# A change to a kernel

A Trainium2 kernel in raw Bass. Each change is traced through the code before it is run; then its result is given, and at the end why.

## The inputs

From the reference program:

~~~python
D_MODEL = 1024
BATCH = 1
SEQ = 512
DEPTH = 1
MIX_WIDTH = D_MODEL
DA_HEADS = 4
DA_QK_DIM = 64
DA_V_DIM = 2 * DA_QK_DIM
DA_WIDTH = DA_HEADS * DA_V_DIM
RET_HEADS = 4
RET_QK_DIM = 64
RET_V_DIM = 2 * RET_QK_DIM
RET_WIDTH = RET_HEADS * RET_V_DIM
Q_BLOCK = 128
RET_CHUNK = 128
EPS = 1e-6
DA_Q_COLS = DA_HEADS * 2 * DA_QK_DIM
DA_K_COLS = DA_HEADS * 2 * DA_QK_DIM
DA_V_COLS = DA_WIDTH
DA_G_COLS = DA_WIDTH
RET_Q_COLS = RET_HEADS * RET_QK_DIM
RET_K_COLS = RET_HEADS * RET_QK_DIM
RET_V_COLS = RET_WIDTH
RET_G_COLS = RET_WIDTH
IN_WIDTH = DA_Q_COLS + DA_K_COLS + DA_V_COLS + DA_G_COLS + RET_Q_COLS + RET_K_COLS + RET_V_COLS + RET_G_COLS
CONV_WIDTH = D_MODEL
CONV_K = 3
N_Q_HEADS = 16
N_KV_HEADS = 4
HEAD_DIM = 64
ATTN_WIDTH = N_Q_HEADS * HEAD_DIM
KV_WIDTH = N_KV_HEADS * HEAD_DIM
WINDOW = 128
BLOCK = 128
N_BRANCHES = 2
NEG_INF = -1e30
IN_COLS = sum(IN_SIZES)
SPLIT_POINTS = tuple(int(c) for c in np.cumsum(IN_SIZES)[:-1])
_drawn_inputs = setup_inputs
def setup_inputs(seed=0):
    out = dict(first_inputs(seed))
    for name, value in second_inputs(seed + 1).items():
        if name != "x":
            out[name + "_2"] = value
    return out
def setup_inputs(seed=0):
    import zlib
    import numpy as np
    out = dict(_drawn_inputs(seed))
    spreads = {}
    factors = {'norm_w': 3.102,
     'q_norm_w': 8.0,
     'k_norm_w': 8.0,
     'lambda_q1': 64.0,
     'lambda_q2': 3.71,
     'lambda_k2': 5.695,
     'subln_w': 8.0,
     'q_norm_g_2': 39.417,
     'k_norm_g_2': 33.595,
     'sinks_2': 64.0,
     'gate_b_2': 64.0,
     'norm_g_2': 3.589}
    for name, (base, spread) in spreads.items():
        noise = np.random.default_rng([zlib.crc32(name.encode()), seed]).standard_normal(out[name].shape)
        drawn = base * np.exp(spread * noise) if base else spread * noise
        out[name] = __import__('jax').numpy.asarray(drawn.astype(out[name].dtype))
    for name, factor in factors.items():
        out[name] = (out[name] * factor).astype(out[name].dtype)
    return out
~~~

## The kernel

This version passes the check below. Parts that the changes do not touch are left out, as marked.

~~~python
from contextlib import ExitStack
import concourse.bass as bass
from concourse import mybir
F32 = mybir.dt.float32
F32R = mybir.dt.float32r
I32 = mybir.dt.int32
ALU = mybir.AluOpType
ACT = mybir.ActivationFunctionType
AXX = mybir.AxisListType.X
P = 128
S = 512
ST = S // P
D = 1024
KC = D // P
EPS = 1e-6
LAMBDA_INIT = 0.8 - 0.6
HD = 64
QK_SCALE = HD ** -0.5
DA_HEADS = 4
RET_HEADS = 4
KV_HEADS = 4
GROUP = 4
TAB = (2 * ST - 1) * P
CENTRE = (ST - 1) * P
BIG = 1e30
R_GATE = 3 * KC
R_KW = R_GATE + 2 * KC
ROWS = R_KW + 5
SLOTS = 4
SPLIT_AHEAD = 3
RSQRT_SEED = 0x5F3759DF
NAT, TRA = "natural", "transposed"
(U_K, U_Q, U_V, U_RQK, U_RV, U_GA, U_GR, U_O0, U_O1, U_KV, U_Q20, U_Q21, U_Z0, U_Z1) = range(14)
U_CONV = 14
U_GATE_A = U_CONV + KC
U_GATE_B = U_GATE_A + KC // 2
U_OUT = U_GATE_B + KC // 2
UNITS = U_OUT + 2
PIECES = 4 * UNITS
CV, CB, CC, CZ, Q2, K2, Z2, G2 = 0, 1024, 2048, 3072, 4096, 5120, 5632, 6656
def unit_columns(u):
    if u < U_CONV:
        return [
            (NAT, [("w_in", 512)]), (NAT, [("w_in", 0)]), (NAT, [("w_in", 1024)]),
            (NAT, [("w_in", 2048)]), (NAT, [("w_in", 2560)]),
            (TRA, [("w_in", 1536 + P * j) for j in range(4)]), (TRA, [("w_in", 3072 + P * j) for j in range(4)]),
            (NAT, [("w_out", 0)]), (NAT, [("w_out", 512)]),
            (NAT, [("w_in_2", K2)]), (NAT, [("w_in_2", Q2)]), (NAT, [("w_in_2", Q2 + 512)]),
            (TRA, [("w_in_2", Z2 + P * j) for j in range(4)]),
            (TRA, [("w_in_2", Z2 + 512 + P * j) for j in range(4)])][u]
    if u < U_GATE_A:
        t = u - U_CONV
        return TRA, [("w_in_2", c + P * t) for c in (CV, CC, CB, CZ)]
    if u < U_OUT:
        t = 2 * ((u - U_GATE_A) % (KC // 2))
        gate, other = (G2, "w_conv_out_2") if u < U_GATE_B else (G2 + D, "w_attn_out_2")
        return TRA, [("w_in_2", gate + P * t), (other, P * t), ("w_in_2", gate + P * t + P), (other, P * t + P)]
    return NAT, [("w_out_2", 512 * (u - U_OUT))]
UNIT = [unit_columns(u) for u in range(UNITS)]
NATURAL_BEFORE = [sum(UNIT[v][0] == NAT for v in range(u)) for u in range(UNITS)]
DA_STEPS = DA_HEADS * ST
WIN_STEPS = ST * KV_HEADS
DA_FIRST = 4 * U_RQK
RET_FIRST = DA_STEPS + 6
RET_NORMS = (RET_FIRST + 3, RET_FIRST + 5, RET_FIRST + 9, RET_FIRST + 11)
WIN_FIRST = 4 * U_Z0 + 5
XD_HOOKS = (7, 8, 9, 10, 15, 16, 17, 18)
TURNS = [("KT", U_Q, 0, 3), ("QT", U_V, 0, 4), ("KT2", U_Q20, 0, 3), ("QT2", U_Q21, 0, 3), ("QT2", U_Z0, 4, 4)]
# ... lines 69 to 94 left out
    for kind, unit, first, later in TURNS:
# ... lines 96 to 152 left out
def tiles_wait(n, half):
    k, phase = divmod(2 * (n - WIN_FIRST) + half, 3)
    return half == 1 and 0 <= k < WIN_STEPS + 2 and phase in (0, 1)
STEPS = {(n, half): steps_after(n, half) for n in range(PIECES) for half in range(2)}
BANK_T_USERS = ("KT", "QT", "TW", "F", "KT2", "QT2", "TP")
T_USE = {}
# ... lines 159 to 162 left out
                T_USE[_step] = len(T_USE)
def tiles_done(n, half):
    u, q = divmod(n, 4)
    if UNIT[u][0] == TRA:
        return [(u, q)] if half == 1 else []
    return [(u, 2 * half), (u, 2 * half + 1)] if q == 3 else []
def build(nc, a):
    with ExitStack() as ctx:
        def sb(name, shape, dt=F32, stack=ctx):
            return stack.enter_context(nc.sbuf_tensor(name, shape, dt))
        def sem(name):
            return ctx.enter_context(nc.semaphore(name))
        w_hi = sb("w_hi", [P, SLOTS, D], F32R)
        landing = ExitStack()
        w_raw = sb("w_raw", [P, SLOTS, D], stack=landing)
        landing.close()
        w_lo = sb("w_lo", [P, SLOTS, D], F32R)
        xt_hi = sb("xt_hi", [P, KC, S], F32R)
        xt_lo = sb("xt_lo", [P, KC, S], F32R)
        ident = sb("ident", [P, P])
        mask = sb("mask", [P, 2 * P])
# ... lines 184 to 195 left out
        half_b = sb("half_b", [P, 16])
# ... lines 197 to 212 left out
        one = ExitStack()
# ... lines 214 to 243 left out
        stage = prob[:].rearrange("p a b s -> p (a b) s")
        two = ExitStack()
        x1 = sb("x1", [P, ST, D], stack=two)
        gT2 = sb("gT2", [P, KC, S], stack=two)
        yc_hi = sb("yc_hi", [P, KC, S], F32R, stack=two)
        yc_lo = sb("yc_lo", [P, KC, S], F32R, stack=two)
        th2 = sb("th2", [P, S], stack=two)
        acc = sb("acc", [P, S], stack=two)
        later = ExitStack()
        o2_hi = sb("o2_hi", [P, KC, S], F32R, stack=later)
        o2_lo = sb("o2_lo", [P, KC, S], F32R, stack=later)
        part = sb("part", [P, KC, S], stack=later)
        later.close()
        turning = ExitStack()
        k_dup = sb("k_dup", [P, ST, S], stack=turning)
# ... lines 259 to 273 left out
        ones = table[:, 1, 0:P]
        diag = (table[:, 1, P:P + S], vt[:])
        pT_hi, pT_lo = (t[:, 6:8, :].rearrange("p c (r q) -> p c r q", r=GROUP) for t in (yc_hi, yc_lo))
        def q2(h):
            if h < 8:
                return q2_stack[:, h, :].rearrange("p (s q) -> p s q", s=ST)
            return (yc_hi if h < 12 else yc_lo)[:, 2:2 + ST, (h % 4) * P:(h % 4 + 1) * P]
        def halves(c):
            return (slice(0, HD), slice(HD, P))[::1 - 2 * c]
        def two_keys(block):
            return score[:].rearrange("p b (h k) -> p h b k", h=2)[:, :, :, block * P:(block + 1) * P]
        def own_scores(rows_):
            return rows_.rearrange("p (h b) k -> p h b k", h=2)
        stage2 = prob2[:].rearrange("p a b s -> p (a b s)").rearrange("p (t s) -> p t s", t=4)
        proj = ctx.enter_context(nc.psum_tensor("proj", [P, SLOTS, S], F32))
        score = ctx.enter_context(nc.psum_tensor("score", [P, 2, S], F32))
        bank_t = ctx.enter_context(nc.psum_tensor("bank_t", [P, S], F32))
        bank_o = ctx.enter_context(nc.psum_tensor("bank_o", [P, S], F32))
        def o2_heads(rows_, odd):
            return bank_o[rows_, :].rearrange("p (c odd q) -> p c odd q", c=2, odd=2)[:, :, odd, :]
# ... lines 294 to 298 left out
        raw_landed = [sem(f"raw_landed{i}") for i in range(SLOTS)]
        hi_done = sem("hi_done")
        w_split = sem("w_split")
        piece_done = sem("piece_done")
        natural_done = sem("natural_done")
        evacuated = [sem(f"evacuated{b}") for b in range(SLOTS)]
# ... lines 305 to 337 left out
        o2_summed = sem("o2_summed")
        o2_gated = sem("o2_gated")
        o2_split = sem("o2_split"); yc_done = sem("yc_done"); merged = sem("merged")
        cv_zero = sem("cv_zero")
        act_chain = sem("act_chain"); dve_chain = sem("dve_chain"); pool_chain = sem("pool_chain")
        out_written = sem("out_written")
        def wait_tile(eng, u, j):
            if UNIT[u][0] == NAT and j < 3:
                eng.wait_ge(natural_done, 3 * NATURAL_BEFORE[u] + j + 1)
            else:
                eng.wait_ge(piece_done, 4 * u + j + 1)
        def wait_evacuated(eng, u, j):
            eng.wait_ge(evacuated[j], u + 1)
        def bank(u, j):
            return proj[:, j, :]
        turn_banks = [bank_t, bank_o]
        xt_banks = [score[:, 0, :], score[:, 1, :], bank_o[:], bank_t[:]]
        xd_banks = xt_banks[0:3]
        N_PARAMS = 18
        block = ctx.enter_context(nc.Block())
        @block.sync
        def _(sp):
            def load_piece(n):
                u, q = divmod(n, 4)
                kind, cols = UNIT[u]
                if kind == NAT:
                    w, c = cols[0]
                    src = a[w][0, 256 * q:256 * q + 256, c:c + 512].rearrange("(k p) c -> p k c", p=P)
                    dst = w_raw[:, n % SLOTS, :].rearrange("p (k c) -> p k c", k=2)
                else:
                    w, c = cols[q]
                    src = a[w][0, :, c:c + P].rearrange("(k p) c -> p k c", p=P)
                    dst = w_raw[:, n % SLOTS, :].rearrange("p (k c) -> p k c", k=KC)
                sp.dma_start(dst, src).then_inc(raw_landed[n % SLOTS], 16)
            for i in range(4):
                cols_i = slice(256 * i, 256 * i + 256)
                sp.dma_start(x_in[:, :, cols_i], a["x"][0, :, cols_i].rearrange("(s p) c -> p s c", p=P)).then_inc(x_landed[i], 16)
                load_piece(i)
            def load_parameters():
                sp.dma_start(rows[0:R_GATE, :], a["conv_w_2"][0].rearrange("k (t p) -> (k t) p", p=P)).then_inc(params, 16)
                sp.dma_start(rows[R_GATE:R_KW, :], a["gate_b_2"].rearrange("o (t p) -> (o t) p", p=P)).then_inc(params, 16)
                for i, w in enumerate(("k_norm_w", "q_norm_w", "k_norm_g_2", "q_norm_g_2")):
                    for h in range(2):
                        sp.dma_start(rows[R_KW + i:R_KW + i + 1, h * HD:(h + 1) * HD], a[w]).then_inc(params, 16)
                sp.dma_start(rows[ROWS - 1:ROWS, :], a["subln_w"]).then_inc(params, 16)
                for i, w in enumerate(("lambda_q1", "lambda_q2", "lambda_k1", "lambda_k2")):
                    sp.dma_start(lam_v[:, i, :], a[w][0, :].partition_broadcast(P)).then_inc(params, 16)
                for i, w in enumerate(("ret_decay_fwd", "ret_decay_bwd")):
                    sp.dma_start(dec[:, 4 * i:4 * i + 4], a[w][0, :].partition_broadcast(P)).then_inc(params, 16)
                sp.dma_start(sink[:], a["sinks_2"][0, :].partition_broadcast(P)).then_inc(params, 16)
            load_parameters()
            for n in range(SLOTS, PIECES):
                sp.wait_ge(piece_done, n - SLOTS + 1)
                load_piece(n)
            for h in range(2):
                for s in range(ST):
                    wait_evacuated(sp, U_OUT + h, s)
                    sp.dma_start(a["out"][0, s * P:(s + 1) * P, h * 512:(h + 1) * 512],
                                 x1[:, s, h * 512:(h + 1) * 512]).then_inc(out_written, 16)
            sp.wait_ge(out_written, 16 * 2 * ST)
        @block.gpsimd
        def _(pool):
            pool.memset(ident[:], 0.0).then_inc(pool_chain, 1)
            pool.wait_ge(pool_chain, 1)
            pool.affine_select(out=ident[:], in_=ident[:], compare_op=ALU.not_equal, fill=1.0, base=0,
                               pattern=[[-1, P]], channel_multiplier=1).then_inc(setup, 1)
            pool.iota(table[:, 0, :].bitcast(I32), pattern=[[1, TAB]], base=-CENTRE, channel_multiplier=-1).then_inc(setup, 1)
            pool.memset(mask[:], 0.0).then_inc(pool_chain, 1)
            pool.wait_ge(pool_chain, 2)
            pool.affine_select(out=mask[:], in_=mask[:], compare_op=ALU.is_ge, fill=BIG, base=P,
                               pattern=[[-1, 2 * P]], channel_multiplier=1).then_inc(pool_chain, 1)
            pool.wait_ge(pool_chain, 3)
            pool.affine_select(out=mask[:], in_=mask[:], compare_op=ALU.is_ge, fill=BIG, base=-1,
                               pattern=[[1, 2 * P]], channel_multiplier=-1).then_inc(setup_mask, 1)
            def round_piece(n):
                slot = n % SLOTS
                pool.wait_ge(raw_landed[slot], 16 * (n // SLOTS) + 16)
                if n >= SLOTS:
                    pool.wait_ge(piece_done, n - SLOTS + 1)
                pool.tensor_scalar(w_hi[:, slot, :], w_raw[:, slot, :], 1.0, 1.0, ALU.mult, ALU.mult).then_inc(hi_done, 1)
            def part_keys(m):
                blocks = [(ALU.is_ge, 0, [[0, GROUP], [1, P]], -1), (ALU.is_ge, -1, [[0, GROUP], [-1, P]], 1)]
                if m < KV_HEADS:
                    blocks = blocks[:1]
                pool.wait_ge(pT_hi_done, m + 1)
                if m:
                    pool.wait_ge(av2_done, m)
                for c, (op, base, pattern, step) in enumerate(blocks):
                    pool.affine_select(out=pT_hi[:, c, :, :], in_=pT[:, 0, :, :], compare_op=op, fill=0.0,
                                       base=base, pattern=pattern, channel_multiplier=step)
                pool.wait_ge(pT_done, m + 1)
                for c, (op, base, pattern, step) in enumerate(blocks):
                    last = pool.affine_select(out=pT_lo[:, c, :, :], in_=pT[:, 1, :, :], compare_op=op, fill=0.0,
                                              base=base, pattern=pattern, channel_multiplier=step)
                last.then_inc(pT_split, 1)
            for n in range(SLOTS - 1):
                round_piece(n)
            for n in range(PIECES):
                for half in range(2):
                    if half == 1 and n + SLOTS - 1 < PIECES:
                        round_piece(n + SLOTS - 1)
                    for kind, m in STEPS[(n, half)]:
                        if kind == "TP":
                            part_keys(m)
        @block.scalar
        def _(act):
            for b, w in enumerate(("norm_w", "norm_g_2")):
                act.dma_start(norm_rows[KC * b:KC * b + KC, :], a[w][0].rearrange("(t p) -> t p", p=P)).then_inc(norms_landed, 16)
            chain = [0]
            def done(ins):
                chain[0] += 1
                ins.then_inc(act_chain, 1)
                act.wait_ge(act_chain, chain[0])
            def take_xt(m):
                b, c = divmod(m, KC)
                act.wait_ge(xt_done, m + 1)
                if m == KC + 4:
                    act.wait_ge(ssq_done, 3 * ST)
                act.activation(x_raw[b][0][:, c, :], xt_banks[c % 4], ACT.Copy, scale=norm_cols[:, m:m + 1]).then_inc(xt_hi_done, 1)
            def row_squares(s):
                for i in range(4):
                    act.wait_ge(x_landed[i], 16)
                act.activation(sq_x[:, s, :], x_in[:, s, :], ACT.Square, accum_out=ssq[:, s:s + 1]).then_inc(ssq_done, 1)
# ... lines 461 to 466 left out
            def square(dst, src, buffers=1):
                if squares[0] >= buffers:
                    act.wait_ge(sq_used, squares[0] - buffers + 1)
                act.activation(dst, src, ACT.Square).then_inc(sq_done, 1)
                squares[0] += 1
            def distance_table(h):
                act.activation(table[:, h % 2, :], diff[:], ACT.Abs, scale=2.0 ** (-8.0 * (h + 1) / DA_HEADS)).then_inc(distance_done, 1)
            last_tanh = ()
            def take_low(m):
                act.wait_ge(av2_done, m + 1)
                if m:
                    act.wait_ge(o2_gated, m)
                for odd in range(2):
                    act.activation(o2_sum[odd * HD:(odd + 1) * HD, :, :], o2_heads(slice(HD, P), odd), ACT.Copy).then_inc(o2_low, 1)
            def take_retention(m):
                act.wait_ge(rt_done, m + 1)
                if m == 6:
                    act.wait_ge(av_done, DA_STEPS)
                dst = rkT[:, m, :] if m < 2 else q_decT[:, m - 2, :] if m < 6 else rqT[:, m - 6, :]
                act.activation(dst, score[:, m % 2, :], ACT.Copy).then_inc(rt_free, 1)
            for n in range(PIECES):
                for half in range(2):
# ... lines 489 to 491 left out
                    for u, j in tiles_done(n, half):
                        if u >= U_CONV and u < U_GATE_A and j in (1, 2):
                            continue
                        if u >= U_GATE_A and (u >= U_OUT or j % 2):
                            continue
                        wait_tile(act, u, j)
                        b = bank(u, j)
# ... lines 499 to 543 left out
                                wait_evacuated(act, u - 1, 1)
                            act.activation(vt[:], b, ACT.Copy).then_inc(evacuated[0], 1)
                        else:
                            if U_CONV < u <= U_GATE_A and last_tanh[0] < U_GATE_A:
                                act.wait_ge(yc_done, u - U_CONV)
                            elif last_tanh:
                                wait_evacuated(act, last_tanh[0], last_tanh[1] + (u >= U_GATE_A))
                            last_tanh = (u, j)
                            if u < U_GATE_A:
                                act.activation(th2[:], b, ACT.Tanh, scale=0.5).then_inc(th_done, 1)
                            else:
                                t = 2 * ((u - U_GATE_A) % (KC // 2)) + j // 2 + (KC if u >= U_GATE_B else 0)
                                act.activation(th2[:], b, ACT.Tanh, bias=half_b[:, t:t + 1], scale=0.5).then_inc(evacuated[j], 1)
                    if (n, half) in ((4 * U_K + 3, 1), (4 * U_Q + 3, 1)):
                        for j in range(ST):
                            wait_evacuated(act, n // 4, j)
                            square((sq, th)[j % 2][:], stage[:, j, :], 2)
# ... lines 561 to 670 left out
        def _(dve):
            chain = [0]
            def done(ins):
                chain[0] += 1
                ins.then_inc(dve_chain, 1)
                dve.wait_ge(dve_chain, chain[0])
# ... lines 677 to 685 left out
            def take_xt_low(m):
                b, c = divmod(m, KC)
                dve.wait_ge(xt_hi_done, m + 1)
                dve.scalar_tensor_tensor(out=x_raw[b][1][:, c, :], in0=xt_banks[c % 4], scalar=norm_cols[:, m:m + 1],
                                         in1=x_raw[b][0][:, c, :].bitcast(F32), op0=ALU.mult, op1=ALU.subtract).then_inc(xt_split, 1)
            def split_piece(n):
                slot = n % SLOTS
                dve.wait_ge(hi_done, n + 1)
                dve.tensor_tensor(w_lo[:, slot, :], w_raw[:, slot, :], w_hi[:, slot, :].bitcast(F32),
                                  ALU.subtract).then_inc(w_split, 1)
            dve.wait_ge(norms_turned, 1)
            dve.tensor_copy(norm_cols[:], bank_t[:, 0:2 * KC]).then_inc(norms_ready, 1)
# ... lines 698 to 732 left out
            def prepare_distances():
                dve.wait_ge(setup, 2)
                dve.tensor_copy(diff[:], table[:, 0, :].bitcast(I32)).then_inc(diff_done, 1)
# ... lines 736 to 745 left out
            def prepare_matrix(h):
                near = diff[:, CENTRE:CENTRE + P]
                done(dve.tensor_scalar(dmat[:, h, :], near, neg_log_b[:, h:h + 1], None, ALU.mult))
                dve.scalar_tensor_tensor(out=dmat[:, h, :], in0=near, scalar=log_g[:, h:h + 1], in1=dmat[:, h, :],
                                         op0=ALU.mult, op1=ALU.min).then_inc(decay_arg, 1)
            sums = [0]
            def head_sums(dst, buf, heads):
                sums[0] += 1
                dve.wait_ge(sq_done, sums[0])
                dve.tensor_reduce(dst, buf.rearrange("p (h d) -> p h d", h=heads), AXX, ALU.add).then_inc(sq_used, 1)
            tanhs = [KC]
            def take_tiles(n, half):
                for u, j in tiles_done(n, half):
# ... lines 759 to 793 left out
                        dve.wait_ge(th_done, tanhs[0])
                        dve.scalar_tensor_tensor(out=gT2[:, 4 * (u - U_Z0) + j, :], in0=th2[:], scalar=1.0, in1=b,
                                                 op0=ALU.add, op1=ALU.mult).then_inc(evacuated[j], 1)
                    elif u in (U_O0, U_O1, U_OUT, U_OUT + 1):
                        if (u, j) == (U_O0, 0):
                            dve.wait_ge(x_again, 16)
                        wait_tile(dve, u, j)
                        h = (u - U_O0) if u <= U_O1 else u - U_OUT
                        xh = x1[:, j, h * 512:(h + 1) * 512]
                        dve.tensor_tensor(xh, b, xh, ALU.add).then_inc(evacuated[j], 1)
                    elif U_CONV <= u < U_GATE_A:
# ... lines 805 to 827 left out
                            done(dve.scalar_tensor_tensor(out=acc[:], in0=acc[:], scalar=0.5, in1=th2[:], op0=ALU.mult, op1=ALU.mult))
                            done(dve.tensor_copy(yc_hi[:, t, :], acc[:]))
                            dve.tensor_tensor(yc_lo[:, t, :], acc[:], yc_hi[:, t, :].bitcast(F32), ALU.subtract).then_inc(yc_done, 1)
                    elif U_GATE_A <= u < U_OUT and j % 2:
                        t = 2 * ((u - U_GATE_A) % (KC // 2)) + j // 2
                        wait_evacuated(dve, u, j - 1)
                        wait_tile(dve, u, j)
                        if u >= U_GATE_B and t:
                            dve.wait_ge(merged, t)
                        dst = part[:, t, :] if u < U_GATE_B else acc[:]
                        dve.scalar_tensor_tensor(out=dst, in0=th2[:], scalar=1.0, in1=b,
                                                 op0=ALU.add, op1=ALU.mult).then_inc(evacuated[j], 1)
                        if u >= U_GATE_B:
                            wait_evacuated(dve, u, j)
                            done(dve.tensor_tensor(acc[:], acc[:], part[:, t, :], ALU.add))
                            done(dve.tensor_scalar(yc_hi[:, t, :], acc[:], 0.5, None, ALU.mult))
                            dve.scalar_tensor_tensor(out=yc_lo[:, t, :], in0=acc[:], scalar=0.5, in1=yc_hi[:, t, :].bitcast(F32),
                                                     op0=ALU.mult, op1=ALU.subtract).then_inc(merged, 1)
            def take_steps(n, half):
                for kind, m in STEPS[(n, half)]:
                    if kind == "XT":
# ... lines 849 to 1040 left out
            for n in range(PIECES):
                for half in range(2):
                    if half == 1 and n + SPLIT_AHEAD < PIECES:
                        split_piece(n + SPLIT_AHEAD)
                    if (n, half) == (4 * U_V + 2, 0):
                        prepare_distances()
                    if n < WIN_FIRST:
                        take_tiles(n, half)
# ... lines 1049 to 1056 left out
        def _(pe):
            def products(out, left, right, first, last):
                pe.matmul(out, left[0], right[0], start=first, stop=False)
                pe.matmul(out, left[0], right[1], start=False, stop=False)
                return pe.matmul(out, left[1], right[0], start=False, stop=last)
# ... lines 1062 to 1072 left out
            def quarters(t):
                return [t[:, c * P:(c + 1) * P] for c in range(4)]
# ... lines 1075 to 1223 left out
            def keep_busy(count):
                for _ in range(count):
                    pe.transpose(bank(U_K, 3)[:, 0:P], ident[:], ident[:])
# ... lines 1227 to 1231 left out
            pe.transpose(bank_t[:, 0:2 * KC], norm_rows[:], ident[0:2 * KC, 0:2 * KC]).then_inc(norms_turned, 1)
            step("XT", 1)
            keep_busy(4)
            for n in range(PIECES):
                u, q = divmod(n, 4)
                slot = n % SLOTS
                if u in (U_KV, U_Q20, U_Q21):
                    left = x_raw[1]
                elif u in (U_O0, U_O1):
                    left = (mix_hi, mix_lo)
                elif u >= U_OUT:
                    left = (yc_hi, yc_lo)
                else:
                    left = (xt_hi, xt_lo)
                if UNIT[u][0] == NAT:
# ... lines 1247 to 1266 left out
                    for e, (kk, s) in enumerate(order):
# ... lines 1268 to 1270 left out
                            pe.wait_ge(xt_split, (KC if u == U_KV else 0) + 2 * q + kk + 1)
                        if u == U_O0 and (s == 0 or q == 3):
                            pe.wait_ge(mixed, 2 * q + kk + 1)
                        if u == U_OUT and (s == 0 or q == 3):
                            pe.wait_ge(merged, 2 * q + kk + 1)
                        if e == 0:
                            pe.wait_ge(w_split, n + 1)
                        k = 2 * q + kk
# ... lines 1279 to 1287 left out
                else:
                    w = [t[:, slot, :].rearrange("p (k c) -> p k c", k=KC) for t in (w_hi, w_lo)]
                    right = left
                    if U_GATE_A <= u < U_OUT and q % 2:
                        right = (yc_hi, yc_lo) if u < U_GATE_B else (o2_hi, o2_lo)
                        if u == U_GATE_A:
                            pe.wait_ge(yc_done, KC)
# ... lines 1295 to 1304 left out
                        if k % 4 == 3:
                            for kind, m in STEPS[(n, k // 4)]:
                                step(kind, m)
_INS = ["x", "norm_w", "w_in", "q_norm_w", "k_norm_w", "lambda_q1", "lambda_k1", "lambda_q2", "lambda_k2", "subln_w",
        "ret_decay_fwd", "ret_decay_bwd", "w_out", "norm_g_2", "w_in_2", "conv_w_2", "q_norm_g_2", "k_norm_g_2",
        "sinks_2", "w_conv_out_2", "w_attn_out_2", "gate_b_2", "w_out_2"]
def kernel(**inputs):
# ... lines 1312 to 1317 left out
    for name in _INS:
        v = _np.ascontiguousarray(inputs[name])
        arrays[f"in_{name}_dram"] = v
        args[name] = nc.dram_tensor(f"in_{name}_dram", v.shape, _mybir.dt.from_np(v.dtype), kind="ExternalInput").ap()
    args["out"] = nc.dram_tensor("out_0_dram", (1, S, D), _mybir.dt.float32, kind="ExternalOutput").ap()
# ... lines 1323 to 1326 left out
~~~

## The check

Each version is built for the chip and then run in the instruction-level simulator with its race detector on. The run must end, and the outputs must be finite and agree with the reference within bounds. A version can fail by a data race, a semaphore race, a deadlock, NaN or inf, wrong values, a read of memory that it has not written, or a refusal by the build. The simulator fills memory that was never written with NaN and refuses most reads of bytes that still belong to an earlier tile.

## Change 1, to the kernel above

~~~diff
--- before.py
+++ after.py
@@ -35,8 +35,23 @@
 U_GATE_A = U_CONV + KC
 U_GATE_B = U_GATE_A + KC // 2
 U_OUT = U_GATE_B + KC // 2
-UNITS = U_OUT + 2
-PIECES = 4 * UNITS
+UNITS = U_OUT
+FINAL = 4 * U_OUT
+GB = [("gate", 0), ("gate", 4), ("out", 0), ("gate", 1), ("out", 4), ("gate", 5), ("out", 1), ("gate", 2),
+      ("out", 5), ("gate", 6), ("out", 2), ("gate", 3), ("gate", 7), ("out", 6), ("out", 3), ("out", 7)]
+MERGE_ORDER = [t for kind, t in GB if kind == "out"]
+(A11, A12, S1, S2, S4, S3, A22) = range(7)
+LEFT = [(0, 0, 0), (0, 4, 0), (1, 4, 256), (1, 0, 0), (1, 4, 0), (1, 0, 256), (0, 4, 256)]
+BANK_OF = [0, 2, 1, 3, 2, 0, 1]
+ADDS = [1, 1, 0, 3, 2, 3, 1]
+PIECES = FINAL + 2 * len(LEFT)
+RING_RAW = {A11: (0, 0), A12: (1, 0), S4: (1, 1)}
+HELD = {S1: 0, S2: 1, S3: 2, A22: 3}
+HELD_BLOCKS = [[(0, 0), (0, 1)], [(0, 0), (0, 1), (1, 1)], [(0, 1), (1, 1)], [(0, 0), (0, 1), (1, 1), (1, 0)]]
+GATHER = [(0, 1), (1, 1), (1, 2), (2, 1), (3, 1), (3, 2), (3, 3)]
+GATHER_AT = FINAL - 2
+def added(product, s, i=0):
+    return 2 * sum(ADDS[:product]) + s * ADDS[product] + i + 1
 CV, CB, CC, CZ, Q2, K2, Z2, G2 = 0, 1024, 2048, 3072, 4096, 5120, 5632, 6656
 def unit_columns(u):
     if u < U_CONV:
@@ -53,9 +68,16 @@
         return TRA, [("w_in_2", c + P * t) for c in (CV, CC, CB, CZ)]
     if u < U_OUT:
         t = 2 * ((u - U_GATE_A) % (KC // 2))
-        gate, other = (G2, "w_conv_out_2") if u < U_GATE_B else (G2 + D, "w_attn_out_2")
-        return TRA, [("w_in_2", gate + P * t), (other, P * t), ("w_in_2", gate + P * t + P), (other, P * t + P)]
-    return NAT, [("w_out_2", 512 * (u - U_OUT))]
+        if u < U_GATE_B:
+            return TRA, [("w_in_2", G2 + P * t), ("w_conv_out_2", P * t), ("w_in_2", G2 + P * t + P), ("w_conv_out_2", P * t + P)]
+        return TRA, [("w_in_2", G2 + D + P * t) if kind == "gate" else ("w_attn_out_2", P * t)
+                     for kind, t in GB[4 * (u - U_GATE_B):4 * (u - U_GATE_B) + 4]]
+def gate_tile(u, j):
+    if u < U_GATE_B:
+        return ("gate", "out")[j % 2], 2 * (u - U_GATE_A) + j // 2
+    return GB[4 * (u - U_GATE_B) + j]
+def gate_place(kind, t):
+    return divmod(4 * U_GATE_B + GB.index((kind, t)), 4)
 UNIT = [unit_columns(u) for u in range(UNITS)]
 NATURAL_BEFORE = [sum(UNIT[v][0] == NAT for v in range(u)) for u in range(UNITS)]
 DA_STEPS = DA_HEADS * ST
@@ -163,6 +185,8 @@
                 T_USE[_step] = len(T_USE)
 def tiles_done(n, half):
     u, q = divmod(n, 4)
+    if n >= FINAL:
+        return []
     if UNIT[u][0] == TRA:
         return [(u, q)] if half == 1 else []
     return [(u, 2 * half), (u, 2 * half + 1)] if q == 3 else []
@@ -177,6 +201,9 @@
         w_raw = sb("w_raw", [P, SLOTS, D], stack=landing)
         landing.close()
         w_lo = sb("w_lo", [P, SLOTS, D], F32R)
+        quarters_of_w = ExitStack()
+        quads = sb("quads", [P, 4, 4, S], stack=quarters_of_w)
+        quarters_of_w.close()
         xt_hi = sb("xt_hi", [P, KC, S], F32R)
         xt_lo = sb("xt_lo", [P, KC, S], F32R)
         ident = sb("ident", [P, P])
@@ -244,7 +271,10 @@
         stage = prob[:].rearrange("p a b s -> p (a b) s")
         two = ExitStack()
         x1 = sb("x1", [P, ST, D], stack=two)
-        gT2 = sb("gT2", [P, KC, S], stack=two)
+        gating = ExitStack()
+        gT2 = sb("gT2", [P, KC, S], stack=gating)
+        gating.close()
+        tanh_b = sb("tanh_b", [P, KC, S], stack=two)
         yc_hi = sb("yc_hi", [P, KC, S], F32R, stack=two)
         yc_lo = sb("yc_lo", [P, KC, S], F32R, stack=two)
         th2 = sb("th2", [P, S], stack=two)
@@ -252,7 +282,11 @@
         later = ExitStack()
         o2_hi = sb("o2_hi", [P, KC, S], F32R, stack=later)
         o2_lo = sb("o2_lo", [P, KC, S], F32R, stack=later)
-        part = sb("part", [P, KC, S], stack=later)
+        summing = ExitStack()
+        part = sb("part", [P, KC, S], stack=summing)
+        summing.close()
+        s_lo = sb("s_lo", [P, KC, S], F32R, stack=later)
+        s_hi = sb("s_hi", [P, KC, S], F32R, stack=later)
         later.close()
         turning = ExitStack()
         k_dup = sb("k_dup", [P, ST, S], stack=turning)
@@ -274,6 +308,16 @@
         ones = table[:, 1, 0:P]
         diag = (table[:, 1, P:P + S], vt[:])
         pT_hi, pT_lo = (t[:, 6:8, :].rearrange("p c (r q) -> p c r q", r=GROUP) for t in (yc_hi, yc_lo))
+        left_parts = ((yc_hi, yc_lo), (s_hi, s_lo))
+        def quad(i, h):
+            return quads[:, i, 2 * h:2 * h + 2, :].rearrange("p k c -> p (k c)")
+        def w_blocks(row, col):
+            return a["w_out_2"][0, 512 * row:512 * row + 512, 512 * col:512 * col + 512].rearrange("(k p) c -> p k c", p=P)
+        def raw_piece(n):
+            product, h = divmod(n - FINAL, 2)
+            if n < FINAL or product in RING_RAW:
+                return w_raw[:, n % SLOTS, :]
+            return quad(HELD[product], h)
         def q2(h):
             if h < 8:
                 return q2_stack[:, h, :].rearrange("p (s q) -> p s q", s=ST)
@@ -340,6 +384,10 @@
         o2_split = sem("o2_split"); yc_done = sem("yc_done"); merged = sem("merged")
         cv_zero = sem("cv_zero")
         act_chain = sem("act_chain"); dve_chain = sem("dve_chain"); pool_chain = sem("pool_chain")
+        quad_landed = [sem(f"quad_landed{i}") for i in range(4)]
+        gathered = [sem(f"gathered{i}") for i in range(4)]
+        s_summed = sem("s_summed"); s_hi_done = sem("s_hi_done"); s_split = sem("s_split")
+        first_tile = sem("first_tile"); p1_copied = sem("p1_copied"); x_added = sem("x_added")
         out_written = sem("out_written")
         def wait_tile(eng, u, j):
             if UNIT[u][0] == NAT and j < 3:
@@ -348,17 +396,30 @@
                 eng.wait_ge(piece_done, 4 * u + j + 1)
         def wait_evacuated(eng, u, j):
             eng.wait_ge(evacuated[j], u + 1)
+        def wait_block(eng, product, s):
+            if s == 0:
+                eng.wait_ge(first_tile, product + 1)
+            else:
+                eng.wait_ge(piece_done, FINAL + 2 * product + 2)
+        def landings(n):
+            return sum(m % SLOTS == n % SLOTS and (m < FINAL or (m - FINAL) // 2 in RING_RAW) for m in range(n + 1))
         def bank(u, j):
             return proj[:, j, :]
         turn_banks = [bank_t, bank_o]
         xt_banks = [score[:, 0, :], score[:, 1, :], bank_o[:], bank_t[:]]
         xd_banks = xt_banks[0:3]
+        block_banks = [[score[:, 0, :], score[:, 1, :]], [bank(U_OUT, 0), bank(U_OUT, 1)], [bank_t[:], bank_o[:]], [bank(U_OUT, 2), bank(U_OUT, 3)]]
         N_PARAMS = 18
         block = ctx.enter_context(nc.Block())
         @block.sync
         def _(sp):
             def load_piece(n):
                 u, q = divmod(n, 4)
+                if n >= FINAL:
+                    product, h = divmod(n - FINAL, 2)
+                    row, col = RING_RAW[product]
+                    sp.dma_start(w_raw[:, n % SLOTS, :].rearrange("p (k c) -> p k c", k=2), w_blocks(row, col)[:, 2 * h:2 * h + 2, :]).then_inc(raw_landed[n % SLOTS], 16)
+                    return
                 kind, cols = UNIT[u]
                 if kind == NAT:
                     w, c = cols[0]
@@ -387,13 +448,22 @@
                 sp.dma_start(sink[:], a["sinks_2"][0, :].partition_broadcast(P)).then_inc(params, 16)
             load_parameters()
             for n in range(SLOTS, PIECES):
+                if n >= FINAL and (n - FINAL) // 2 not in RING_RAW:
+                    continue
+                if n == FINAL:
+                    u, j = gate_place("gate", KC - 1)
+                    sp.wait_ge(piece_done, 4 * u + j + 1)
+                    for i in range(4):
+                        row, col = HELD_BLOCKS[i][0]
+                        sp.dma_start(quads[:, i, :, :], w_blocks(row, col)).then_inc(quad_landed[i], 16)
                 sp.wait_ge(piece_done, n - SLOTS + 1)
                 load_piece(n)
-            for h in range(2):
-                for s in range(ST):
-                    wait_evacuated(sp, U_OUT + h, s)
-                    sp.dma_start(a["out"][0, s * P:(s + 1) * P, h * 512:(h + 1) * 512],
-                                 x1[:, s, h * 512:(h + 1) * 512]).then_inc(out_written, 16)
+            for row, col, product, i in ((0, 0, A12, 0), (0, 1, S4, 0), (1, 1, S3, 0), (1, 0, A22, 0)):
+                for s in range(2):
+                    sp.wait_ge(x_added, added(product, s, i))
+                    t = 2 * row + s
+                    sp.dma_start(a["out"][0, t * P:(t + 1) * P, col * 512:(col + 1) * 512],
+                                 x1[:, t, col * 512:(col + 1) * 512]).then_inc(out_written, 16)
             sp.wait_ge(out_written, 16 * 2 * ST)
         @block.gpsimd
         def _(pool):
@@ -409,12 +479,24 @@
             pool.wait_ge(pool_chain, 3)
             pool.affine_select(out=mask[:], in_=mask[:], compare_op=ALU.is_ge, fill=BIG, base=-1,
                                pattern=[[1, 2 * P]], channel_multiplier=-1).then_inc(setup_mask, 1)
+            def gather(i, step):
+                row, col = HELD_BLOCKS[i][step]
+                if step == 1:
+                    pool.wait_ge(quad_landed[i], 16)
+                else:
+                    pool.wait_ge(gathered[i], 16 * (step - 1))
+                pool.dma_start(quads[:, i, :, :], w_blocks(row, col),
+                               accum_op=ALU.add).then_inc(gathered[i], 16)
             def round_piece(n):
                 slot = n % SLOTS
-                pool.wait_ge(raw_landed[slot], 16 * (n // SLOTS) + 16)
+                product = (n - FINAL) // 2
+                if n < FINAL or product in RING_RAW:
+                    pool.wait_ge(raw_landed[slot], 16 * landings(n))
+                else:
+                    pool.wait_ge(gathered[HELD[product]], 16 * (len(HELD_BLOCKS[HELD[product]]) - 1))
                 if n >= SLOTS:
                     pool.wait_ge(piece_done, n - SLOTS + 1)
-                pool.tensor_scalar(w_hi[:, slot, :], w_raw[:, slot, :], 1.0, 1.0, ALU.mult, ALU.mult).then_inc(hi_done, 1)
+                pool.tensor_scalar(w_hi[:, slot, :], raw_piece(n), 1.0, 1.0, ALU.mult, ALU.mult).then_inc(hi_done, 1)
             def part_keys(m):
                 blocks = [(ALU.is_ge, 0, [[0, GROUP], [1, P]], -1), (ALU.is_ge, -1, [[0, GROUP], [-1, P]], 1)]
                 if m < KV_HEADS:
@@ -439,6 +521,8 @@
                     for kind, m in STEPS[(n, half)]:
                         if kind == "TP":
                             part_keys(m)
+                    if half == 1 and 0 <= n - GATHER_AT < len(GATHER):
+                        gather(*GATHER[n - GATHER_AT])
         @block.scalar
         def _(act):
             for b, w in enumerate(("norm_w", "norm_g_2")):
@@ -492,7 +576,7 @@
                     for u, j in tiles_done(n, half):
                         if u >= U_CONV and u < U_GATE_A and j in (1, 2):
                             continue
-                        if u >= U_GATE_A and (u >= U_OUT or j % 2):
+                        if u >= U_GATE_A and gate_tile(u, j)[0] == "out":
                             continue
                         wait_tile(act, u, j)
                         b = bank(u, j)
@@ -544,6 +628,11 @@
                                 wait_evacuated(act, u - 1, 1)
                             act.activation(vt[:], b, ACT.Copy).then_inc(evacuated[0], 1)
                         else:
+                            if u >= U_GATE_B:
+                                t = gate_tile(u, j)[1]
+                                act.wait_ge(o2_split, KC)
+                                act.activation(tanh_b[:, t, :], b, ACT.Tanh, bias=half_b[:, KC + t:KC + t + 1], scale=0.5).then_inc(evacuated[j], 1)
+                                continue
                             if U_CONV < u <= U_GATE_A and last_tanh[0] < U_GATE_A:
                                 act.wait_ge(yc_done, u - U_CONV)
                             elif last_tanh:
@@ -552,8 +641,18 @@
                             if u < U_GATE_A:
                                 act.activation(th2[:], b, ACT.Tanh, scale=0.5).then_inc(th_done, 1)
                             else:
-                                t = 2 * ((u - U_GATE_A) % (KC // 2)) + j // 2 + (KC if u >= U_GATE_B else 0)
+                                t = gate_tile(u, j)[1]
                                 act.activation(th2[:], b, ACT.Tanh, bias=half_b[:, t:t + 1], scale=0.5).then_inc(evacuated[j], 1)
+                    if n == FINAL + 2 * A11 + 1:
+                        wait_block(act, A11, half)
+                        act.wait_ge(merged, KC)
+                        act.activation((th2, acc)[half][:], block_banks[0][half], ACT.Copy).then_inc(p1_copied, 1)
+                    for u, j in tiles_done(n, half):
+                        if u >= U_GATE_B and gate_tile(u, j)[0] == "out" and gate_tile(u, j)[1] >= 4:
+                            c = gate_tile(u, j)[1] - 4
+                            act.wait_ge(s_summed, c + 1)
+                            for t in (c, c + 4):
+                                act.activation(s_hi[:, t, :], part[:, t, :], ACT.Copy, scale=0.5).then_inc(s_hi_done, 1)
                     if (n, half) in ((4 * U_K + 3, 1), (4 * U_Q + 3, 1)):
                         for j in range(ST):
                             wait_evacuated(act, n // 4, j)
@@ -691,7 +790,7 @@
             def split_piece(n):
                 slot = n % SLOTS
                 dve.wait_ge(hi_done, n + 1)
-                dve.tensor_tensor(w_lo[:, slot, :], w_raw[:, slot, :], w_hi[:, slot, :].bitcast(F32),
+                dve.tensor_tensor(w_lo[:, slot, :], raw_piece(n), w_hi[:, slot, :].bitcast(F32),
                                   ALU.subtract).then_inc(w_split, 1)
             dve.wait_ge(norms_turned, 1)
             dve.tensor_copy(norm_cols[:], bank_t[:, 0:2 * KC]).then_inc(norms_ready, 1)
@@ -794,11 +893,11 @@
                         dve.wait_ge(th_done, tanhs[0])
                         dve.scalar_tensor_tensor(out=gT2[:, 4 * (u - U_Z0) + j, :], in0=th2[:], scalar=1.0, in1=b,
                                                  op0=ALU.add, op1=ALU.mult).then_inc(evacuated[j], 1)
-                    elif u in (U_O0, U_O1, U_OUT, U_OUT + 1):
+                    elif u in (U_O0, U_O1):
                         if (u, j) == (U_O0, 0):
                             dve.wait_ge(x_again, 16)
                         wait_tile(dve, u, j)
-                        h = (u - U_O0) if u <= U_O1 else u - U_OUT
+                        h = u - U_O0
                         xh = x1[:, j, h * 512:(h + 1) * 512]
                         dve.tensor_tensor(xh, b, xh, ALU.add).then_inc(evacuated[j], 1)
                     elif U_CONV <= u < U_GATE_A:
@@ -828,21 +927,69 @@
                             done(dve.scalar_tensor_tensor(out=acc[:], in0=acc[:], scalar=0.5, in1=th2[:], op0=ALU.mult, op1=ALU.mult))
                             done(dve.tensor_copy(yc_hi[:, t, :], acc[:]))
                             dve.tensor_tensor(yc_lo[:, t, :], acc[:], yc_hi[:, t, :].bitcast(F32), ALU.subtract).then_inc(yc_done, 1)
-                    elif U_GATE_A <= u < U_OUT and j % 2:
-                        t = 2 * ((u - U_GATE_A) % (KC // 2)) + j // 2
+                    elif U_GATE_A <= u < U_GATE_B and gate_tile(u, j)[0] == "out":
+                        t = gate_tile(u, j)[1]
                         wait_evacuated(dve, u, j - 1)
                         wait_tile(dve, u, j)
-                        if u >= U_GATE_B and t:
-                            dve.wait_ge(merged, t)
-                        dst = part[:, t, :] if u < U_GATE_B else acc[:]
-                        dve.scalar_tensor_tensor(out=dst, in0=th2[:], scalar=1.0, in1=b,
+                        dve.scalar_tensor_tensor(out=part[:, t, :], in0=th2[:], scalar=1.0, in1=b,
                                                  op0=ALU.add, op1=ALU.mult).then_inc(evacuated[j], 1)
-                        if u >= U_GATE_B:
-                            wait_evacuated(dve, u, j)
-                            done(dve.tensor_tensor(acc[:], acc[:], part[:, t, :], ALU.add))
-                            done(dve.tensor_scalar(yc_hi[:, t, :], acc[:], 0.5, None, ALU.mult))
-                            dve.scalar_tensor_tensor(out=yc_lo[:, t, :], in0=acc[:], scalar=0.5, in1=yc_hi[:, t, :].bitcast(F32),
-                                                     op0=ALU.mult, op1=ALU.subtract).then_inc(merged, 1)
+                    elif u >= U_GATE_B and gate_tile(u, j)[0] == "out":
+                        t = gate_tile(u, j)[1]
+                        wait_evacuated(dve, *gate_place("gate", t))
+                        wait_tile(dve, u, j)
+                        if MERGE_ORDER.index(t):
+                            dve.wait_ge(merged, MERGE_ORDER.index(t))
+                        dve.scalar_tensor_tensor(out=acc[:], in0=tanh_b[:, t, :], scalar=1.0, in1=b,
+                                                 op0=ALU.add, op1=ALU.mult).then_inc(evacuated[j], 1)
+                        wait_evacuated(dve, u, j)
+                        done(dve.tensor_tensor(part[:, t, :], acc[:], part[:, t, :], ALU.add))
+                        done(dve.tensor_scalar(yc_hi[:, t, :], part[:, t, :], 0.5, None, ALU.mult))
+                        dve.scalar_tensor_tensor(out=yc_lo[:, t, :], in0=part[:, t, :], scalar=0.5, in1=yc_hi[:, t, :].bitcast(F32),
+                                                 op0=ALU.mult, op1=ALU.subtract).then_inc(merged, 1)
+                        if t >= 4:
+                            left_sums(t - 4)
+            def left_sums(c):
+                m11, m21, m12, m22 = (part[:, t, r * 256:r * 256 + 256] for t in (c, c + 4) for r in range(2))
+                dve.wait_ge(merged, MERGE_ORDER.index(c + 4) + 1)
+                done(dve.tensor_tensor(m22, m22, m21, ALU.subtract))
+                done(dve.tensor_tensor(m21, m11, m21, ALU.subtract))
+                done(dve.scalar_tensor_tensor(out=m11, in0=m22, scalar=-1.0, in1=m11, op0=ALU.mult, op1=ALU.subtract))
+                dve.scalar_tensor_tensor(out=m12, in0=m12, scalar=-1.0, in1=m11, op0=ALU.mult, op1=ALU.subtract).then_inc(s_summed, 1)
+            def left_lows(c):
+                for i, t in enumerate((c, c + 4)):
+                    dve.wait_ge(s_hi_done, 2 * c + i + 1)
+                    last = dve.scalar_tensor_tensor(out=s_lo[:, t, :], in0=part[:, t, :], scalar=0.5, in1=s_hi[:, t, :].bitcast(F32),
+                                                    op0=ALU.mult, op1=ALU.subtract)
+                last.then_inc(s_split, 1)
+            def add_blocks(product, s):
+                x11, x12, x21, x22 = (x1[:, 2 * row + s, col * 512:(col + 1) * 512] for row in range(2) for col in range(2))
+                p7, p5, p2, p6 = (banks[s] for banks in block_banks)
+                p4, p3 = p5, p2
+                w, v = (th2, acc)[s][:], tanh_b[:, s, :]
+                def add(i, out, one, other, op=ALU.add):
+                    if added(product, s, i) > 1:
+                        dve.wait_ge(x_added, added(product, s, i) - 1)
+                    dve.tensor_tensor(out, one, other, op).then_inc(x_added, 1)
+                if product != S1:
+                    wait_block(dve, product, s)
+                if product == A11:
+                    dve.wait_ge(p1_copied, s + 1)
+                    add(0, x11, x11, w)
+                elif product == A12:
+                    add(0, x11, x11, p2)
+                elif product == S2:
+                    add(0, w, w, p6)
+                    add(1, v, w, p5)
+                    add(2, x12, x12, v, ALU.subtract)
+                elif product == S4:
+                    add(0, x12, x12, p3, ALU.subtract)
+                    add(1, x22, x22, v, ALU.subtract)
+                elif product == S3:
+                    add(0, x22, x22, p7, ALU.subtract)
+                    add(1, x21, x21, w)
+                    add(2, x21, x21, p7)
+                elif product == A22:
+                    add(0, x21, x21, p4)
             def take_steps(n, half):
                 for kind, m in STEPS[(n, half)]:
                     if kind == "XT":
@@ -1042,6 +1189,12 @@
                 for half in range(2):
                     if half == 1 and n + SPLIT_AHEAD < PIECES:
                         split_piece(n + SPLIT_AHEAD)
+                    if half == 0 and n > 4 * U_GATE_B and n <= FINAL:
+                        u, j = divmod(n - 1, 4)
+                        if u >= U_GATE_B and gate_tile(u, j)[0] == "out" and gate_tile(u, j)[1] >= 4:
+                            left_lows(gate_tile(u, j)[1] - 4)
+                    if n >= FINAL and (n - FINAL) % 2:
+                        add_blocks((n - FINAL) // 2, half)
                     if (n, half) == (4 * U_V + 2, 0):
                         prepare_distances()
                     if n < WIN_FIRST:
@@ -1232,15 +1385,13 @@
             pe.transpose(bank_t[:, 0:2 * KC], norm_rows[:], ident[0:2 * KC, 0:2 * KC]).then_inc(norms_turned, 1)
             step("XT", 1)
             keep_busy(4)
-            for n in range(PIECES):
+            for n in range(FINAL):
                 u, q = divmod(n, 4)
                 slot = n % SLOTS
                 if u in (U_KV, U_Q20, U_Q21):
                     left = x_raw[1]
                 elif u in (U_O0, U_O1):
                     left = (mix_hi, mix_lo)
-                elif u >= U_OUT:
-                    left = (yc_hi, yc_lo)
                 else:
                     left = (xt_hi, xt_lo)
                 if UNIT[u][0] == NAT:
@@ -1271,8 +1422,6 @@
                             pe.wait_ge(xt_split, (KC if u == U_KV else 0) + 2 * q + kk + 1)
                         if u == U_O0 and (s == 0 or q == 3):
                             pe.wait_ge(mixed, 2 * q + kk + 1)
-                        if u == U_OUT and (s == 0 or q == 3):
-                            pe.wait_ge(merged, 2 * q + kk + 1)
                         if e == 0:
                             pe.wait_ge(w_split, n + 1)
                         k = 2 * q + kk
@@ -1288,7 +1437,7 @@
                 else:
                     w = [t[:, slot, :].rearrange("p (k c) -> p k c", k=KC) for t in (w_hi, w_lo)]
                     right = left
-                    if U_GATE_A <= u < U_OUT and q % 2:
+                    if u >= U_GATE_A and gate_tile(u, q)[0] == "out":
                         right = (yc_hi, yc_lo) if u < U_GATE_B else (o2_hi, o2_lo)
                         if u == U_GATE_A:
                             pe.wait_ge(yc_done, KC)
@@ -1305,6 +1454,35 @@
                         if k % 4 == 3:
                             for kind, m in STEPS[(n, k // 4)]:
                                 step(kind, m)
+            for n in range(FINAL, PIECES):
+                slot = n % SLOTS
+                product, h = divmod(n - FINAL, 2)
+                source, chunk, token = LEFT[product]
+                if n == FINAL:
+                    pe.wait_ge(score2_read, WIN_STEPS)
+                w = [t[:, slot, :].rearrange("p (k c) -> p k c", k=2) for t in (w_hi, w_lo)]
+                pe.wait_ge(w_split, n + 1)
+                for e, (kk, s) in enumerate([(kk, s) for kk in range(2) for s in range(2)] if h == 0 else [(kk, s) for s in range(2) for kk in range(2)]):
+                    k = 2 * h + kk
+                    if product in (A11, A12) and s == 0:
+                        pe.wait_ge(merged, MERGE_ORDER.index(chunk + k) + 1)
+                    if product == S1 and s == 0:
+                        pe.wait_ge(s_split, k + 1)
+                    if k == 0:
+                        if product == A12:
+                            pe.wait_ge((pT_split, o2_summed)[s], (WIN_STEPS, 2 * WIN_STEPS)[s])
+                        elif product == S1:
+                            wait_evacuated(pe, U_OUT - 1, s)
+                        elif product == S2:
+                            wait_evacuated(pe, U_OUT - 1, 2 + s)
+                        elif product in (S4, S3, A22):
+                            pe.wait_ge(x_added, added({S4: A12, S3: S2, A22: S2}[product], s, int(product == A22)))
+                    last = products(block_banks[BANK_OF[product]][s], [t[:, chunk + k, token + s * P:token + (s + 1) * P] for t in left_parts[source]],
+                                    [t[:, kk, :] for t in w], k == 0, k == 3)
+                    if e == 3:
+                        last.then_inc(piece_done, 1)
+                    elif h == 1 and e == 1:
+                        last.then_inc(first_tile, 1)
 _INS = ["x", "norm_w", "w_in", "q_norm_w", "k_norm_w", "lambda_q1", "lambda_k1", "lambda_q2", "lambda_k2", "subln_w",
         "ret_decay_fwd", "ret_decay_bwd", "w_out", "norm_g_2", "w_in_2", "conv_w_2", "q_norm_g_2", "k_norm_g_2",
         "sinks_2", "w_conv_out_2", "w_attn_out_2", "gate_b_2", "w_out_2"]
~~~

### Trace

1. Hunks in order.
 - Constants: `UNITS = 30`, `FINAL = 120`, `PIECES = 134`, with tables `GB`, `LEFT`, `BANK_OF`, `ADDS`, `HELD`, `GATHER`.
 - Gate-B columns follow `GB`; `tiles_done` is empty from n = 120.
 - SBUF: `quads` (32 KiB) overlays `xt_hi`/`xt_lo`, `tanh_b` overlays `gT2`, `s_lo` overlays `part`, and `s_hi` is new (16 KiB).
 - Fourteen semaphores; `block_banks` pairs the eight PSUM banks.
 - Sync: ring loads, four quad loads, output stores gated by `x_added`.
 - Pool: `gather` accumulate DMAs; `round_piece` sources.
 - ACT: `tanh_b`, `s_hi`, the copy of product 1.
 - DVE: merge, `left_sums`, `left_lows`, `add_blocks`.
 - PE: output loop replaced by seven products of two pieces.

2. Is the algebra right? With `part` blocks A11, A21 (tile c) and A12, A22 (tile c+4), `left_sums` gives m22 = A22−A21, m21 = A11−A21, m11 = A21−A22−A11, m12 = A11+A22−A12−A21. `LEFT` places these under S1, S3, S2, S4. The held right sides are B11+B12, B11+B12+B22, B12+B22 and all four blocks.
 w = P1+P6 = (A21−A22)(B11+B12+B22) − A11(B12+B22).
 v = w+P5 = (A21−A22)B22 − A11(B12+B22).
 x12 −v −P3 adds A11B12+A12B22. x22 −v −P7 adds A21B12+A22B22. x21 +w+P7+P4 adds A21B11+A22B21. x11 takes P1+P2. All four are correct. The 0.5 sits in both `yc_*` and `s_*`.

3. Do bank names match? `p7, p5, p2, p6` unpacks pairs 0 to 3. `BANK_OF = [0,2,1,3,2,0,1]` puts P1/P7 on 0, P5/P4 on 1, P2/P3 on 2, P6 on 3. The aliases `p4, p3 = p5, p2` agree. Each accumulation has its own 2 KiB bank, and `start` comes only at k == 0, so interleaving s at h = 0 clears no other group's bits.

4. Can quads overwrite live xt? The last gate is GB index 12: unit 29, j 0, n = 116. Sync waits `piece_done` ≥ 117 before the quad loads; later pieces use o2, yc or s. Closed by `sp.wait_ge(piece_done, 4 * u + j + 1)`.

5. Ring accounting. n = 120 to 123 are loaded, 124 to 127 are held, 128 and 129 are loaded. `landings(128)` = 30 + n=120 + n=128 = 32, which matches 32 increments-of-16 on slot 0. `w_raw` and `w_lo` share bytes, so load 128 must follow PE's reading of piece 124: it waits `piece_done` ≥ 125. Split 124 writes w_lo slot 0 after round 124 waited `piece_done` ≥ 121. Closed.

6. Gathers. At n = 118 half 1 comes (0,1), then one per n through (3,3) at n = 124. Step 1 waits `quad_landed[i]`; later steps wait 16·(step−1) on `gathered[i]`. The Trainium skill warns that an accumulating DMA beside another access to the same bytes loses data and must wait for the earlier semaphore; each gather on one buffer does. Round 124 runs at n = 121 (needs 16, issued at 118); 126 at n = 123 (needs 32, issued by 120); 130 at n = 127; 132 at n = 129 (needs 48, issued by 124). Accumulation issued from GpSimd is SWDGE, as required.

7. Merge path. Every `out` in GB follows its gate, for example o7 at index 15 after g7 at 12. `MERGE_ORDER = [0,4,1,5,2,6,3,7]`. DVE waits the gate's `evacuated` and its own piece. Is `part[0]` from gate A known complete? Its increment was `evacuated[1]`. PE needed that bank free before piece 105 (the bank wait itself is in a left-out line), and DVE's wait for piece 106 follows. The odd tiles sit behind bank 3 and piece 107 alike.
 `left_sums(c)` waits merged, chains with `done`, and raises `s_summed`. ACT then writes `s_hi` for c and c+4; DVE at the next n waits `s_hi_done` 2c+1 and 2c+2 before overwriting `part` in place as `s_lo`. The last is c = 3 at n = 120. Closed.

8. Is `tanh_b` over `gT2` safe? ACT waits `o2_split` ≥ KC first. The increments are left out, as are PE's o2 waits; nothing printed contradicts the count. DVE reuses `tanh_b[:, s, :]` as v only at n = 127, long after its own reads.

9. Product semaphores. A11 waits merged per chunk at s == 0 (k = 3: 7); A12 reaches 8; S1 waits `s_split` k+1 up to 4, covering both chunk groups, so S2, S4, S3 and A22 are covered.
 `x_added` runs A11 1,2; A12 3,4; S2 5–7, 8–10; S4 11–14; S3 15–20; A22 21,22. S4 reuses pair 2 after 3/4. S3 reuses pair 0 after 5/8, which follow `p1_copied`. A22 reuses pair 1 after 6/9, the P5 reads. S1 and S2 wait for unit 29's evacuations. Pair 0 and pair 2 first use wait on `score2_read`, `pT_split` and `o2_summed`, whose producers are partly left out.

10. Could DVE and PE block each other? At n = 121 half 0 DVE waits `first_tile` 1; splits through 123 are already issued, and PE 121 needs w_split 122. Half 1 needs split 124: gathered[0], piece_done 121. At n = 127, split 130 needs piece_done 127, and PE 126 needs only earlier work. At n = 133 DVE waits for PE's `first_tile` 7 and then `piece_done` 134. No cycle appears.

11. th2/acc copies: ACT waits merged 8, after the final acc read, which `done` completed. Every add takes at most one tensor input from PSUM, which VectorE requires. Banks being read are never the bank PE is filling: s = 0 is read under `first_tile` while PE fills s = 1's bank.

12. Stores: x11 after A12, x12 after S4, x22 after S3, x21 after A22; eight stores give 128, the final wait. Other x1 columns written meanwhile are disjoint.

13. Space: the only net growth is `s_hi`, 16 KiB in `later`. The sum of the visible large tensors (w 32, xt 32, x1/tanh_b/yc/th2/acc 68, later 64 KiB) is about 196 KiB plus small and left-out tensors against about 208 KiB. The total cannot be formed; this remains a risk.

14. No fault follows from printed lines. The riskiest new access is the quad load over xt, closed by the wait for the last gate piece; next is the unseen space total. The forecast is a pass.

Verdict before the run: it passes the check (chance of passing: 77 in 100).

### Result

The version passed the check.

## Why change 1 passed

A near version failed with a data race:

~~~text
PsumBankConflict: PSUM bank conflict (core 0): DVE READ(score) and the earlier Activation READ(score) both use PSUM bank 4, partitions 0-31, and nothing orders them: the earlier instruction is Activation instruction #506 and engine DVE is only synchronized with Activation instructions through #505.
Prior Instruction I-1902 : ACT Activation wait:S[merged]>=8 out=[dt.float32@th2_set:[[512, 128], [1, 512]]] in=[dt.float32@score_set:[[1024, 128], [1, 512]], 0, 1, 0] func=ActivationFunctionType.Copy  update:S[p1_copied]++1
[cut]
~~~

From that version to this one:

~~~diff
--- before.py
+++ after.py
@@ -964,6 +964,6 @@
             def add_blocks(product, s):
                 x11, x12, x21, x22 = (x1[:, 2 * row + s, col * 512:(col + 1) * 512] for row in range(2) for col in range(2))
-                p1, p5, p2, p6 = (banks[s] for banks in block_banks)
-                p7, p4, p3 = p1, p5, p2
+                p7, p5, p2, p6 = (banks[s] for banks in block_banks)
+                p4, p3 = p5, p2
                 w, v = (th2, acc)[s][:], tanh_b[:, s, :]
                 def add(i, out, one, other, op=ALU.add):
@@ -971,12 +971,12 @@
                         dve.wait_ge(x_added, added(product, s, i) - 1)
                     dve.tensor_tensor(out, one, other, op).then_inc(x_added, 1)
-                if ADDS[product]:
+                if product != S1:
                     wait_block(dve, product, s)
                 if product == A11:
-                    add(0, x11, x11, p1)
+                    dve.wait_ge(p1_copied, s + 1)
+                    add(0, x11, x11, w)
                 elif product == A12:
                     add(0, x11, x11, p2)
                 elif product == S2:
-                    dve.wait_ge(p1_copied, s + 1)
                     add(0, w, w, p6)
                     add(1, v, w, p5)
~~~

The easiest place to break is PSUM pair 0, `[score[:, 0, :], score[:, 1, :]]`. After `wait_block` for A11, ACT copies each bank to `th2` or `acc` and raises `p1_copied`. In the near version DVE, released by the same block wait, ran `add(0, x11, x11, p1)` on the same bank; its `dve.wait_ge(p1_copied, s + 1)` came only under S2. The message names the ACT copy from `score` to `th2`, waiting `merged>=8` and incrementing `p1_copied`, against a DVE read of bank 4. The DVE instruction is not printed; it is likely that A11 add. The message says DVE was synchronized only through ACT #505, while the copy is #506.

Here the wait stands under A11, before `add(0, x11, x11, w)`, and the add reads the SBUF copy. DVE next reads pair 0 as `p7` in S3, later on its queue than that wait, so the copies are complete. The deciding rule comes from the message and the Trainium skill's PSUM page, which agree: two engines on one bank and quadrant need an order, reads against reads included.

The trace in hindsight. The forecast was right. Step 9 came closest to the deciding place ("which follow p1_copied"), but for PE reuse. Step 11 tested bank sharing only against PE ("never the bank PE is filling") and never asked whether ACT and DVE read one bank together, so the risk the near version shows went unnamed. Its line closes it: `dve.wait_ge(p1_copied, s + 1)` under A11. Steps 7, 8 and 9 rest partly on left-out lines (PE's bank waits, the `o2_split` count, the producers of `score2_read` and `o2_summed`). Step 13 left the space total open. The pass settles these doubts for the check: the build found room, and the simulator reported no race. No chip run is shown.

To carry over. When a change has two engines consume one PSUM result, check reader against reader per bank and quadrant, besides writer against reader. Here one engine's copy must signal before the other engine next touches that bank, and that other engine can read the SBUF copy.
